# A change to a kernel

A Trainium2 kernel in raw Bass for eight cores. Each change is traced through the code before it is run; then its result is given, and at the end why.

## The inputs

From the reference program:

~~~python
D_MODEL = 1024
BATCH = 16
SEQ = 2048
DEPTH = 1
N_MEM = 256
D_CONV = D_MODEL
CONV_WIDTH = 3
FOX_HEAD_DIM = 128
FOX_HEADS = D_MODEL // FOX_HEAD_DIM
FOX_WIDTH = FOX_HEADS * FOX_HEAD_DIM
XA_HEADS = 4
XA_HEAD_DIM = D_MODEL // XA_HEADS
XA_WIDTH = XA_HEADS * XA_HEAD_DIM
D_FF = -(-8 * D_MODEL // (3 * 256)) * 256
Q_BLOCK = 128
EPS = 1e-6
IN_SPLITS = (D_CONV, D_CONV, D_CONV, FOX_WIDTH, FOX_WIDTH, FOX_WIDTH, XA_WIDTH,
             D_MODEL, D_MODEL, D_MODEL, FOX_HEADS)
IN_COLS = sum(IN_SPLITS)
def setup_inputs(seed: int = 0) -> dict:
    key = jax.random.key(seed)
    ks = jax.random.split(key, 24)
    f32 = jnp.float32
    nrm = lambda k, shape, fan: jax.random.normal(k, shape, f32) * fan ** -0.5
    gain = lambda k, shape: 1.0 + 0.02 * jax.random.normal(k, shape, f32)
    L = DEPTH
    return {
        "x": jax.random.normal(ks[0], (BATCH, SEQ, D_MODEL), f32),
        "mem": jax.random.normal(ks[1], (BATCH, N_MEM, D_MODEL), f32),
        "norm1_g": gain(ks[2], (L, D_MODEL)),
        "w_in": nrm(ks[3], (L, D_MODEL, IN_COLS), D_MODEL),
        "conv_w": nrm(ks[4], (L, CONV_WIDTH, D_CONV), CONV_WIDTH),
        "conv_b": 0.02 * jax.random.normal(ks[5], (L, D_CONV), f32),
        "fox_f_bias": 2.0 + 2.0 * jax.random.uniform(ks[6], (L, FOX_HEADS), f32),
        "fox_q_g": gain(ks[7], (L, FOX_HEAD_DIM)),
        "fox_k_g": gain(ks[8], (L, FOX_HEAD_DIM)),
        "mem_norm_g": gain(ks[9], (L, D_MODEL)),
        "w_mem_kv": nrm(ks[10], (L, D_MODEL, 2 * XA_WIDTH), D_MODEL),
        "xa_q_g": gain(ks[11], (L, XA_HEAD_DIM)),
        "xa_k_g": gain(ks[12], (L, XA_HEAD_DIM)),
        "w_br_conv": nrm(ks[13], (L, D_CONV, D_MODEL), D_CONV),
        "w_br_fox": nrm(ks[14], (L, FOX_WIDTH, D_MODEL), FOX_WIDTH),
        "w_br_xa": nrm(ks[15], (L, XA_WIDTH, D_MODEL), XA_WIDTH),
        "w_o": nrm(ks[16], (L, D_MODEL, D_MODEL), D_MODEL),
        "norm2_g": gain(ks[17], (L, D_MODEL)),
        "w_ffn_in": nrm(ks[18], (L, D_MODEL, 2 * D_FF), D_MODEL),
        "w_ffn_out": nrm(ks[19], (L, D_FF, D_MODEL), D_FF),
    }
~~~

## The kernel

This version passes the check below. Parts that the changes do not touch are left out, as marked.

~~~python
import math
from contextlib import ExitStack
import numpy as np
import concourse.bass as bass
import concourse.mybir as mybir
from concourse.bass_utils import run_bass_kernel_spmd
F32 = mybir.dt.float32
BF16 = mybir.dt.bfloat16
AF = mybir.ActivationFunctionType
ALU = mybir.AluOpType
N_CORES = 8
D = 1024
S = 2048
NB = 2
NT = S // 128
KC = D // 128
NMEM = 256
DFF = 2816
NF = DFF // 128
IN_COLS = 10248
OFF_CB, OFF_CC, OFF_CV, OFF_FQ, OFF_FK, OFF_FV, OFF_XQ, OFF_GA, OFF_GB, OFF_GC, OFF_FF = (
    0, 1024, 2048, 3072, 4096, 5120, 6144, 7168, 8192, 9216, 10240)
EPS = 1e-6
NEG = -30000.0
V_STEP = 130
V_END = 8 * NT * V_STEP
BOUNDARY_SHARE = 3.0
SCALE_FOX = 1.0 / math.sqrt(128.0)
SCALE_XA = 1.0 / 16.0
GATE_OFF = {"fox": OFF_GB, "conv": OFF_GA, "xa": OFF_GC}
FOX_BLOCKS = [(qb, j) for qb in range(4) for j in range(4 * qb + 4)]
class Engine:
    def __init__(self, e):
        self.e = e
        self.passed = {}
    def wait_ge(self, sem, value):
        if self.passed.get(id(sem), 0) < value:
            self.passed[id(sem)] = value
            self.e.wait_ge(sem, value)
def weave(main, side, every):
    out = []
    side = list(side)
    n = 0
    for chunk in main:
        out.append(chunk)
        n += 1
        if side and n % every == 0:
            out.append(side.pop(0))
    return out + side
def norm_front(i):
    return [("nsq", i), ("nln", i), ("nrs", i), ("xn", i)]
def turned_by_dma(i):
    which, b, t = i
    return which == "1" and b > 0 or which == "2" and t >= 8
def norm_back(i):
    return [("dtr", i)] if turned_by_dma(i) else [("tr", i), ("tre", i)]
def order_norm1(b):
    out = []
    for t in range(NT):
        loads_ = range(3) if t == 0 else range(t + 2, min(t + 3, NT))
        out.append([("xload", ("1", b, n)) for n in loads_] + norm_front(("1", b, t))
                   + (norm_back(("1", b, t - 1)) if t else []))
    out.append(norm_back(("1", b, NT - 1)))
    return out
def order_v(b):
    out = []
    for t in range(NT):
        out.append(([("vones", b)] if t == 0 else []) + [("mm", ("v", b, t, 0)), ("vev0", (b, t)), ("mm", ("v", b, t, 1)), ("vev1", (b, t)),
                    ("wf", (b, t))])
    return out
def order_first_head(b):
    units = [(which, T) for T in range(4) for which in (0, 1)]
    decay = {1: [("lfadd", b), ("lfexp", b), ("lfln", b)], 3: [("dz", b), ("dzev", b)],
             4: [("dc", b), ("dcev", b)], 5: [("de", b), ("deev", b), ("bias", b)]}
    out = []
    for u in range(len(units) + 1):
        chunk = []
        if u < len(units):
            k = ("kq", b, 0) + units[u]
            chunk += [("mm", k), ("sq", k)] + ([("kqn", k)] if units[u][0] == 0 else [])
        if u > 0:
            k = ("kq", b, 0) + units[u - 1]
            chunk += [("ss", k), ("rln", k), ("rs", k)] + ([("kqn", k)] if units[u - 1][0] == 1 else [])
        out.append(chunk + decay.get(u, []))
    return out
def fox_filler(b, h):
    out = []
    due = {}
    def add(key, behind):
        out.append([("part", key)])
        out.append([("mm", key)])
        for late, what in behind:
            due.setdefault(len(out) - 1 + late, []).extend(what)
    def unit(which, T):
        k = ("kq", b, h + 1, which, T)
        if which == 0:
            add(k, [(0, [("sq", k), ("kqn", k)]), (2, [("ss", k), ("rln", k), ("rs", k)])])
        else:
            add(k, [(0, [("sq", k)]), (2, [("ss", k), ("rln", k)]), (3, [("rs", k), ("kqn", k)])])
    for T in range(4):
        k = (b, h, T)
        if h < 7:
            unit(0, T)
        add(("cc",) + k, [(0, [("ccev", k)])])
        taps = [("tap2", k)], [("tap1", k)], [("tap0", k)]
        if h < 7:
            behind = [(1, taps[0]), (2, taps[1]), (3, taps[2])]
        else:
            behind = [(1, taps[0] + taps[1]), (2, taps[2])]
        add(("cv",) + k, [(0, [("uhead", k), ("umul", k)])] + behind)
        if h < 7:
            unit(1, T)
        add(("cb",) + k, [(0, [("yconv", k)])])
    for n in sorted(due):
        if n < len(out):
            out[n] = [s for s in due[n] if s[0] == "ss"] + out[n] + [s for s in due[n] if s[0] != "ss"]
        else:
            out.append(due[n])
    return out
def order_fox(b):
    seq = [(h, i) for h in range(8) for i in range(len(FOX_BLOCKS))]
    out = [[("qk", (b, 0, 0)), ("exp", (b, 0, 0)), ("qk", (b, 0, 1)), ("exp", (b, 0, 1))]]
    late = []
    for h in range(8):
        filler = fox_filler(b, h)
        share = [BOUNDARY_SHARE if j == 4 * qb + 3 else 1.0 for qb, j in FOX_BLOCKS]
        total, so_far, given = sum(share), 0.0, 0
        for i, (qb, j) in enumerate(FOX_BLOCKS):
            chunk = [("pv", (b, h, i))] + (late.pop(0) if late else [])
            if j == 4 * qb + 3:
                k = (b, h, qb)
                chunk += [("orec", k), ("onorm", k + (0,)), ("onorm", k + (1,))]
                late = [[("ytr", k), ("yfox", k)]]
            n = h * len(FOX_BLOCKS) + i + 2
            if n < len(seq):
                chunk += [("qk", (b,) + seq[n]), ("exp", (b,) + seq[n])]
            so_far += share[i]
            upto = round(len(filler) * so_far / total)
            for piece in filler[given:upto]:
                chunk += piece
            given = upto
            out.append(chunk)
    return out + late
def order_merge(b, name):
    out = []
    for f in range(KC):
        for T in range(4):
            k = (name, b, f, T)
            chunk = [("mm", ("gate",) + k), ("gsig", k), ("mm", ("proj",) + k), ("gmul", k)]
            if name != "fox":
                chunk.append(("madd", k))
            out.append(chunk)
    return out
def order_mem(b):
    out = [[("xload", ("m", b, 0)), ("xload", ("m", b, 1))], norm_front(("m", b, 0)),
           norm_front(("m", b, 1)) + norm_back(("m", b, 0)),
           norm_back(("m", b, 1))]
    for hx in range(4):
        k = [("mk", b, hx, c) for c in range(2)]
        out.append([("mm", k[0]), ("sq", k[0]), ("mm", k[1]), ("sq", k[1]), ("ss", ("mk", b, hx)),
                    ("rln", ("mk", b, hx)), ("rs", ("mk", b, hx)), ("kqn", k[0]), ("kqn", k[1])])
    for half in range(2):
        for mt in range(2):
            out.append([("mm", ("mv", b, half, mt)), ("mvev", (b, half, mt))])
    return out
def order_xa(b):
    seq = [(hx, T) for hx in range(4) for T in range(4)]
    out = []
    for n in range(len(seq) + 2):
        chunk = []
        if n < len(seq):
            hx, T = seq[n]
            for c in range(2):
                k = ("xq", b, hx, c, T)
                chunk += [("mm", k), ("sq", k)]
        if 0 <= n - 1 < len(seq):
            for mc in range(2):
                k = (b,) + seq[n - 1] + (mc,)
                chunk += [("xqk", k), ("xexp", k)]
        if n >= 2:
            k = (b,) + seq[n - 2]
            chunk += [("xl", k), ("xlln", k), ("xlrec", k)]
            for c in range(2):
                chunk += [("xpv", k + (c,)), ("yxa", k + (c,))]
        if n < len(seq):
            k = ("xq", b) + seq[n]
            chunk += [("ss", k), ("rln", k), ("rs", k)]
            chunk += [("kqn", ("xq", b, seq[n][0], c, seq[n][1])) for c in range(2)]
        out.append(chunk)
    return out
def order_wo(b):
    def mms(t):
        return [("mm", ("wo", b, t, 0)), ("mm", ("wo", b, t, 1))]
    def sums(t):
        i = ("2", b, t)
        return [("woadd", (b, t, 0)), ("woadd", (b, t, 1)), ("x1st", (b, t)), ("nsq", i), ("nln", i), ("nrs", i)]
    out = [mms(0) + mms(1) + sums(0)]
    for t in range(NT):
        chunk = []
        if t + 2 < NT:
            chunk += mms(t + 2)
        if t + 1 < NT:
            chunk += sums(t + 1)
        chunk.append(("xn", ("2", b, t)))
        if t + 5 < NT:
            chunk.append(("xload", ("2", b, t + 5)))
        if t:
            chunk += norm_back(("2", b, t - 1))
        out.append(chunk)
    out.append(norm_back(("2", b, NT - 1)))
    return out
def order_ffn_in(b, hb):
    out = []
    for f in range(NF):
        for T2 in range(2):
            k = (b, hb, f, T2)
            out.append([("mm", ("fg",) + k), ("silu", k), ("mm", ("fu",) + k), ("fmul", k)])
    return out
def order_ffn_out(b, hb):
    tiles = [(half, tl) for half in range(2) for tl in range(8)]
    out = [[("yload", (b, hb) + tiles[n]) for n in range(3)]]
    for n, tile in enumerate(tiles):
        k = (b, hb) + tile
        out.append(([("yload", (b, hb) + tiles[n + 3])] if n + 3 < len(tiles) else [])
                   + [("mm", ("fo",) + k), ("foadd", k), ("ost", k)])
    return out
def order_all():
    chunks = []
    for b in range(NB):
        if b == 0:
            n1 = order_norm1(0)
            v = order_v(0)
            chunks += n1[:3] + v[:1] + [[("cols", 0), ("colsev", 0)]] + weave(n1[3:], v[1:], 1)
        else:
            chunks += order_v(b)
        chunks += order_first_head(b) + order_fox(b)
        chunks += order_merge(b, "fox") + weave(order_merge(b, "conv"), order_mem(b), 2)
        chunks += order_xa(b) + [[("xload", ("2", b, t)) for t in range(5)]] + order_merge(b, "xa")
        wo = order_wo(b)
        chunks += wo[:10] + weave(order_ffn_in(b, 0), wo[10:], 5)
        rest = order_ffn_out(b, 0) + order_ffn_in(b, 1) + order_ffn_out(b, 1)
        chunks += weave(rest, order_norm1(b + 1), 4) if b + 1 < NB else rest
    return [step for chunk in chunks for step in chunk]
def build_program():
    nc = bass.Bass("TRN2", target_bir_lowering=False)
    def din(name, shape):
        return nc.dram_tensor(name, shape, F32, kind="ExternalInput").ap()
    x_d = din("x", [NB * S, D])
    mem_d = din("mem", [NB * NMEM, D])
    n1g_d = din("norm1_g", [1, D])
    w_in = din("w_in", [D, IN_COLS])
    conv_w_d = din("conv_w", [3, D])
    conv_b_d = din("conv_b", [1, D])
    fbias_d = din("fox_f_bias", [1, 8])
    fqg_d = din("fox_q_g", [1, 128])
    fkg_d = din("fox_k_g", [1, 128])
    mng_d = din("mem_norm_g", [1, D])
    wmkv = din("w_mem_kv", [D, 2 * D])
    xqg_d = din("xa_q_g", [1, 256])
    xkg_d = din("xa_k_g", [1, 256])
    wbr = {"conv": din("w_br_conv", [D, D]), "fox": din("w_br_fox", [D, D]), "xa": din("w_br_xa", [D, D])}
    wo_d = din("w_o", [D, D])
    n2g_d = din("norm2_g", [1, D])
    wfi = din("w_ffn_in", [D, 2 * DFF])
    wfo = din("w_ffn_out", [DFF, D])
    c_ident = din("c_ident", [128, 128])
    c_utri = din("c_utri", [128, 128])
    c_mjj = din("c_mjj", [128, 128])
    c_mjji = din("c_mjji", [128, 128])
    c_mneg = din("c_mneg", [128, 128])
    out_d = nc.dram_tensor("out", [NB * S, D], F32, kind="ExternalOutput").ap()
    steps = order_all()
    nth = {}
    per_kind = {}
    for step in steps:
        per_kind[step[0]] = per_kind.get(step[0], 0) + 1
        nth[step] = per_kind[step[0]]
    def stationary_chunks(kind, b, rest, p, src, c0):
        return {(kind, b) + rest + (p,): (8, src[:, c0 + p * 256:c0 + (p + 1) * 256])}
    chunks = {}
    for b in range(NB):
        for half in range(2):
            for kh in range(2):
                rows_, cols_ = slice(kh * 512, (kh + 1) * 512), slice(half * 512, (half + 1) * 512)
                chunks[("v", b, half, kh)] = (4, w_in[rows_, OFF_FV + half * 512:OFF_FV + (half + 1) * 512])
                chunks[("wo", b, half, kh)] = (4, wo_d[rows_, cols_])
                chunks[("mv", b, half, kh)] = (4, wmkv[rows_, D + half * 512:D + (half + 1) * 512])
            for hb in range(2):
                for kh in range(6):
                    chunks[("fo", b, hb, half, kh)] = (4 if kh < 5 else 2, wfo[kh * 512:min((kh + 1) * 512, DFF), cols_])
        for p in range(4):
            for kind, src, c0 in (("k", w_in, OFF_FK), ("q", w_in, OFF_FQ), ("cc", w_in, OFF_CC), ("cv", w_in, OFF_CV),
                                  ("cb", w_in, OFF_CB), ("mk", wmkv, 0), ("xq", w_in, OFF_XQ)):
                chunks.update(stationary_chunks(kind, b, (), p, src, c0))
            for name in ("fox", "conv", "xa"):
                chunks.update(stationary_chunks("gate", b, (name,), p, w_in, GATE_OFF[name]))
                chunks.update(stationary_chunks("proj", b, (name,), p, wbr[name], 0))
        for hb in range(2):
            for p in range(NF // 2):
                chunks.update(stationary_chunks("fg", b, (hb,), p, wfi, 0))
                chunks.update(stationary_chunks("fu", b, (hb,), p, wfi, DFF))
    def chunks_of(k):
        what = k[0]
        if what in ("v", "wo", "mv"):
            b, half = (k[1], k[2]) if what == "mv" else (k[1], k[3])
            return [(what, b, half, kh) for kh in range(2)]
        if what == "fo":
            return [k[:4] + (kh,) for kh in range(6)]
        if what == "kq":
            _, b, h, which, T = k
            return [("kq"[which], b, h // 2)]
        if what in ("xq", "mk"):
            return [k[:3]]
        if what in ("gate", "proj"):
            _, name, b, f, T = k
            return [(what, b, name, f // 2)]
        if what in ("fg", "fu"):
            return [k[:3] + (k[3] // 2,)]
        return [(what, k[1], k[2] // 2)]
    opens, closes = {}, {}
    for n, (kind, k) in enumerate(steps):
        if kind in ("part", "mm"):
            for c in chunks_of(k):
                opens.setdefault(c, n)
                closes[c] = n
    loads = sorted(opens, key=lambda c: (opens[c], chunks_of(steps[opens[c]][1]).index(c)))
    W_PLACES = [("B", i) for i in range(6)], [("U", i) for i in range(4)], [("Z", i) for i in range(5)]
    w_place, w_value, w_free = {}, {}, {}
    w_count, held = {}, {}
    for c in loads:
        what, b = c[0], c[1]
        if c == ("k", b, 0) and b:
            for place_ in W_PLACES[1]:
                held[place_] = (steps.index(("mm", ("fu", b - 1, 1, NF - 1, 1))), None)
        if c == ("fg", b, 0, 0):
            for place_ in W_PLACES[2]:
                held[place_] = (steps.index(("mm", ("proj", "xa", b, 7, 3))), None)
        allowed = (W_PLACES[1] if what in ("k", "q") else W_PLACES[0] + W_PLACES[2]
                   if what in ("fg", "fu", "fo") or what == "v" and b else W_PLACES[0])
        p = min(allowed, key=lambda x: held.get(x, (-1, None))[0])
        w_free[c] = held.get(p)
        assert w_free[c] is None or w_free[c][0] < opens[c]
        w_place[c] = p
        held[p] = (closes[c], c)
        w_count[p] = w_count.get(p, 0) + 16
        w_value[c] = w_count[p]
    place, before = {}, {}
    users = {}
    def take(step, ring, at, freed_by):
        place[step] = at
        before[step] = users.get((ring, at))
        users[(ring, at)] = freed_by
    turn = {}
    def next_of(name, of):
        turn[name] = turn.get(name, -1) + 1
        return of[turn[name] % len(of)]
    TR = 7
    mm_frees = {"v": lambda k: ("vev0", k[1:3]) if k[3] == 0 else ("vev1", k[1:3]),
                "kq": lambda k: ("kqn", k), "mk": lambda k: ("kqn", k), "xq": lambda k: ("kqn", k),
                "gate": lambda k: ("gsig", k[1:]), "proj": lambda k: ("gmul", k[1:]),
                "mv": lambda k: ("mvev", k[1:]), "cc": lambda k: ("ccev", k[1:]), "cv": lambda k: ("umul", k[1:]),
                "cb": lambda k: ("yconv", k[1:]), "wo": lambda k: ("woadd", k[1:]),
                "fg": lambda k: ("silu", k[1:]), "fu": lambda k: ("fmul", k[1:]), "fo": lambda k: ("foadd", k[1:])}
    G_RING = ("G", (5, 6, 7))
    mm_ring = {"kq": G_RING, "cc": G_RING, "cv": G_RING, "cb": G_RING, "mk": ("mk", (4, 5)), "mv": ("mk", (4, 5)),
               "wo": ("wo", (3, 4, 5, 6)), "fg": ("F", (0, 1, 2)), "fu": ("F", (0, 1, 2))}
    XA_RING = ("X", (4, 5, 6, 7))
    begun = set()
    for step in steps:
        kind, k = step
        if kind in ("part", "mm"):
            if k not in begun:
                take(("mm", k), "bank", next_of(*mm_ring.get(k[0], ("P", (0, 1, 2, 3)))), mm_frees[k[0]](k))
                begun.add(k)
        elif kind == "ss":
            ring = {"kq": ("S", (0, 1, 2)), "mk": ("mss", (6,)), "xq": XA_RING}[k[0]]
            take(step, "bank", next_of(*ring), ("rln", k))
        elif kind == "tr":
            take(step, "bank", TR, ("tre", k))
        elif kind == "wf" and k[1] == 0:
            take(step, "bank", 4, ("lfadd", k[0]))
        elif kind in ("dz", "dc", "de"):
            take(step, "bank", {"dz": 3, "dc": 3, "de": 4}[kind], (kind + "ev", k))
        elif kind == "cols":
            take(step, "bank", 5, ("colsev", 0))
        elif kind == "qk":
            take(step, "bank", next_of("S", (0, 1, 2)), ("exp", k))
        elif kind == "xqk":
            take(step, "bank", next_of(*XA_RING), ("xexp", k))
        elif kind == "xpv":
            take(step, "bank", next_of(*XA_RING), ("yxa", k))
        elif kind == "xl":
            take(step, "bank", next_of(*XA_RING), ("xlln", k))
        elif kind == "pv" and FOX_BLOCKS[k[2]][1] == 0:
            qb = FOX_BLOCKS[k[2]][0]
            take(step, "bank", 3, ("onorm", (k[0], k[1], qb, 0)))
            take(("pv2", k), "bank", 4, ("onorm", (k[0], k[1], qb, 1)))
        elif kind == "ytr":
            take(step, "bank", next_of("S", (0, 1, 2)), ("yfox", k))
        elif kind == "xload":
            if k[0] == "2":
                take(step, "xt", next_of("xt5", range(5)), ("x1st", k[1:]))
            else:
                take(step, "xt", next_of("xt3", range(3)), ("xn", k))
        elif kind == "yload":
            take(step, "yt", next_of("yt", (0, 1, 2, 3)), ("ost", k))
        elif kind == "nsq":
            take(step, "st", next_of("st", (0, 1, 2, 3)), ("xn", k))
        elif kind == "xn":
            take(step, "xnb", next_of("xnb", (0, 1)), ("dtr" if turned_by_dma(k) else "tr", k))
        elif kind == "sq":
            end = ("ss", k[:-1]) if k[0] == "mk" else ("ss", (k[0], k[1], k[2], k[4])) if k[0] == "xq" else ("ss", k)
            take(step, "sq", next_of("sq", (0, 1)), end)
        elif kind == "rln":
            end = k if k[0] == "kq" else k[:3] + (1,) + k[3:]
            if k[0] != "kq" or k[3] == 1:
                take(step, "tmp", next_of("tmp01", (0, 1)), ("kqn", end))
        elif kind == "xlln":
            take(step, "tmp", next_of("tmp23", (2, 3)), ("yxa", k + (1,)))
        elif kind == "lfadd":
            take(step, "tmp", 5, ("bias", k))
        elif kind == "orec":
            take(step, "tmp", next_of("tmp45", (4, 5)), ("ytr", k))
        elif kind == "gsig":
            take(step, "tmp", next_of("tmpg", (2, 3, 4, 5)), ("gmul", k) if k[0] == "fox" else ("madd", k))
        elif kind == "ccev":
            take(step, "tmp", 2, ("umul", k))
# ... lines 428 to 446 left out
    for step in steps:
        kind, k = step
        if kind in ("xload", "x1st"):
            s = place[step if kind == "xload" else ("xload", ("2",) + k)]
            xt_count[s] += 16
            xt_value[step] = (s, xt_count[s])
# ... lines 453 to 460 left out
    with ExitStack() as es:
        def sb(name, shape, dt):
            return es.enter_context(nc.sbuf_tensor(name, shape, dt))
        def ps(name, shape, dt):
            return es.enter_context(nc.psum_tensor(name, shape, dt))
        def semaphore(name):
            return es.enter_context(nc.semaphore(name))
        sem = {kind: semaphore("s_" + kind) for kind in per_kind if kind not in ("part", "xload", "yload", "x1st", "ost", "dtr")}
        s_dtr = [semaphore(f"dtr{i}") for i in range(2)]
        s_w = {p: semaphore(f"dw{p[0]}{p[1]}") for ps_ in W_PLACES for p in ps_}
        s_x = [semaphore(f"dx{i}") for i in range(5)]
        s_y = [semaphore(f"dy{i}") for i in range(4)]
        s_gt, s_wf = semaphore("dgt"), semaphore("dwf")
        s_consta, s_constb = semaphore("dconstA"), semaphore("dconstB")
        s_rawcols = semaphore("s_rawcols")
        s_ones, s_ident = semaphore("s_ones"), semaphore("s_ident")
        def at(kind, what):
            return sem[kind], nth[(kind, what)]
        def transposed(i):
            if turned_by_dma(i):
                s, value = dtr_value[i]
                return s_dtr[s], value
            return at("tre", i)
        regions = [sb("R0", [128, 16384], BF16), sb("R1", [128, 16384], BF16)]
        fm = [r[:].rearrange("p (a b) -> p a b", a=KC) for r in regions]
        VYC = sb("VYC", [128, V_END + 16384], BF16)
# ... lines 487 to 490 left out
        W = sb("W", [128, 6 * 2048], BF16)
# ... lines 492 to 495 left out
        pbs = [sb(f"pb{i}", [128, 512], BF16) for i in range(4)]
        sqs = [sb(f"sq{i}", [128, 512], BF16) for i in range(2)]
        us = [sb(f"u{i}", [128, 514], F32) for i in range(2)]
        sts = [sb(f"st{i}", [128, 4], F32) for i in range(4)]
# ... lines 500 to 525 left out
        def H(b):
            return fm[b % 2]
        def G(b):
            return fm[(b + 1) % 2]
        def V_tile(h, j):
            c0 = (h * NT + j) * V_STEP
            return VYC[:, c0:c0 + 129]
        def o_block(q):
            return bank[3 + q // 2][:, (q % 2) * 129:(q % 2 + 1) * 129]
        def o_pair(half):
            return bank[3 + half][:, 0:258].rearrange("p (a b) -> p a b", b=129)
        def yfox_tile(h):
            c0 = (h - 1) * NT * V_STEP
            return Q0[:] if h == 0 else VYC[:, c0:c0 + 2048]
        def yq_tile(k):
            t = tmps[place[("orec", k)]]
            return t[:, 0:256].bitcast(BF16), t[:, 256:260]
        def chunk_tile(c):
            where, i = w_place[c]
            if where == "B":
                flat = W[:, i * 2048:(i + 1) * 2048]
            elif where == "U":
                flat = regions[(c[1] + 1) % 2][:, 8192 + i * 2048:8192 + (i + 1) * 2048]
            else:
                flat = VYC[:, 22528 + i * 2048:22528 + (i + 1) * 2048]
            return flat.rearrange("p (a b) -> p a b", a=4 if c[0] in ("v", "wo", "mv", "fo") else 8)
        def col(i):
            return cols[:, i:i + 1]
        def kq_tile(b, which, h):
            s = 2 * (h % 2) + which
            return regions[(b + 1) % 2][:, s * 2048:(s + 1) * 2048]
        def key_scales(h, T):
            return key_scale[:, (h % 2) * NT + T * 4:(h % 2) * NT + T * 4 + 4]
        def xq_tile(hx):
            c0 = 8192 + (hx % 2) * 4096
            return VYC[:, c0:c0 + 4096].rearrange("p (a b) -> p a b", a=2)
        def tcols(T):
            return slice(T * 512, (T + 1) * 512)
        def norm_dst(i):
            which, b, t = i
            return (memT_v if which == "m" else H(b))[:, :, t * 128:(t + 1) * 128]
        def rms_tile(step):
            return tmps[place[step]]
        def slot_of_norm(i):
            return sts[place[("nsq", i)]]
        def tmp_of(kind, k):
            return tmps[place[(kind, k)]]
# ... lines 573 to 577 left out
        def sync_program(e):
# ... lines 579 to 581 left out
            for step in steps:
                kind, k = step
                if kind == "xload":
                    which, b, t = k
                    if gain_no[(which, b)] > n_gain:
# ... lines 587 to 609 left out
                elif kind == "dtr":
# ... lines 611 to 614 left out
                    else:
                        e.wait_ge(*at("mm", ("gate", "xa", b, 7, 3)))
                    s, value = dtr_value[k]
                    nc.sync.dma_start_transpose(out=norm_dst(k), in_=xnbs[place[("xn", k)]][:]).then_inc(s_dtr[s], 16)
# ... lines 619 to 646 left out
        def pool_program(e):
            e = Engine(e)
            for n, c in enumerate(loads):
                kcn, src = chunks[c]
                if w_free[c]:
                    e.wait_ge(*at(*steps[w_free[c][0]]))
# ... lines 653 to 660 left out
        N_CONSTB = 16 * 11
        def tensor_program(e):
            e = Engine(e)
            def group(out, pairs, s):
                n = len(pairs)
                for i, (l, r) in enumerate(pairs):
                    m = nc.tensor.matmul(out, lhsT=l, rhs=r, start=(i == 0), stop=(i == n - 1))
                m.then_inc(s, 1)
            def operands(k):
# ... lines 670 to 681 left out
                if what == "fo":
                    _, b, hb, half, tl = k
                    return [(aT_v[:, f, tl * 128:(tl + 1) * 128], ws[f // 4][:, f % 4, :], cs[f // 4])
                            for f in range(NF)]
                if what == "mk":
                    _, b, hx, c = k
                    return [(ws[0][:, kc, c * 128:(c + 1) * 128], memT_v[:, kc, :], cs[0]) for kc in range(KC)]
                if what in ("fg", "fu"):
# ... lines 690 to 693 left out
                if what == "kq":
                    _, b, f, which, T = k
                elif what == "xq":
                    _, b, hx, f, T = k
                elif what in ("gate", "proj"):
                    _, name, b, f, T = k
                else:
                    _, b, f, T = k
                if what != "proj":
                    src = [H(b)[:, kc, tcols(T)] for kc in range(KC)]
                elif name == "fox":
                    src = [yfox_tile(kc)[:, tcols(T)] for kc in range(KC)]
                else:
# ... lines 707 to 709 left out
            for step in steps:
                kind, k = step
                free = before.get(step)
                if kind in ("ss", "tr", "wf", "dz", "dc", "de", "cols", "qk", "xqk", "xpv", "xl", "pv", "ytr") and free:
                    e.wait_ge(*at(*free))
                if kind in ("part", "mm"):
                    what = k[0]
                    out = bank[place[("mm", k)]]
                    if what == "mk":
                        out = out[:, 0:NMEM]
                    pairs = operands(k)
                    first = done_of.get(k, 0)
                    end = len(pairs) // 2 if kind == "part" else len(pairs)
                    done_of[k] = end
                    if first == 0:
# ... lines 725 to 729 left out
                        elif what == "proj":
                            _, name, b, f, T = k
                            if name == "fox":
                                e.wait_ge(*at("yfox", (b, 7, T)))
                            elif name == "conv":
                                e.wait_ge(*at("yconv", (b, 7, T)))
                            else:
                                e.wait_ge(*at("yxa", (b, 3, T, 1)))
                        elif what in ("mk", "mv"):
                            e.wait_ge(*transposed(("m", k[1], 1)))
                        elif what == "wo":
                            e.wait_ge(*at("madd", ("xa", k[1], 7, k[2] // 4)))
                        elif what in ("fg", "fu"):
                            e.wait_ge(*transposed(("2", k[1], k[2] * 8 + k[4] * 4 + 3)))
                        elif what == "fo":
                            e.wait_ge(*at("fmul", (k[1], k[2], NF - 1, k[4] // 4)))
                    for i in range(first, end):
                        l, r, c = pairs[i]
                        e.wait_ge(s_w[w_place[c]], w_value[c])
                        m = nc.tensor.matmul(out, lhsT=l, rhs=r, start=(i == 0), stop=(i == len(pairs) - 1))
                    if kind == "mm":
                        m.then_inc(sem["mm"], 1)
                elif kind == "ss":
                    if k[0] == "kq":
                        tiles, n = [("sq", k)], 512
                    elif k[0] == "mk":
                        tiles, n = [("sq", k + (c,)) for c in range(2)], NMEM
                    else:
                        tiles, n = [("sq", k[:3] + (c,) + k[3:]) for c in range(2)], 512
                    e.wait_ge(s_ones, 2)
                    for tile in tiles:
                        e.wait_ge(*at(*tile))
                    if k[0] == "kq" and k[3] == 0:
                        for i in range(4):
                            m = nc.tensor.matmul(bank[place[step]][:, i:i + 1],
                                                 lhsT=sqs[place[tiles[0]]][:, i * 128:(i + 1) * 128],
                                                 rhs=ones_bf[:, 0:1], start=True, stop=True)
                        m.then_inc(sem["ss"], 1)
                        continue
                    group(bank[place[step]][:, 0:n], [(ones_bf[:], sqs[place[tile]][:, 0:n]) for tile in tiles],
                          sem["ss"])
                elif kind == "tr":
                    e.wait_ge(s_ident, 1)
# ... lines 773 to 800 left out
                elif kind == "qk":
# ... lines 802 to 805 left out
                    s = bank[place[step]]
                    e.wait_ge(*at("kqn", ("kq", b, h, 0, j // 4)))
                    e.wait_ge(*at("kqn", ("kq", b, h, 1, qb)))
                    m = nc.tensor.matmul(s[:, c0:512], lhsT=kq_tile(b, 0, h)[:, j * 128:(j + 1) * 128],
                                         rhs=kq_tile(b, 1, h)[:, qb * 512 + c0:(qb + 1) * 512], start=True, stop=(r < 0))
# ... lines 811 to 835 left out
                elif kind == "xqk":
                    b, hx, T, mc = k
                    e.wait_ge(*at("kqn", ("mk", b, hx, 1)))
                    e.wait_ge(*at("kqn", ("xq", b, hx, 1, T)))
                    group(bank[place[step]], [(xa_kT[:, 2 * hx + c, mc * 128:(mc + 1) * 128],
                                               xq_tile(hx)[:, c, tcols(T)]) for c in range(2)], sem["xqk"])
                elif kind == "xl":
                    b, hx, T = k
                    e.wait_ge(*at("xexp", k + (1,)))
                    group(bank[place[step]], [(ones_bf[:], pbs[place[("xexp", k + (mc,))]][:]) for mc in range(2)],
                          sem["xl"])
                elif kind == "xpv":
                    b, hx, T, c = k
                    f = 2 * hx + c
                    e.wait_ge(*at("mvev", (b, 1, 1)))
                    e.wait_ge(*at("xexp", (b, hx, T, 1)))
                    group(bank[place[step]], [(xa_V[:, mc, f * 128:(f + 1) * 128],
                                               pbs[place[("xexp", (b, hx, T, mc))]][:]) for mc in range(2)],
                          sem["xpv"])
        def scalar_program(e):
# ... lines 856 to 867 left out
            for step in steps:
                kind, k = step
                free = before.get(step)
                if kind == "nsq":
                    st = slot_of_norm(k)
                    s, value = xt_value[("xload", k)]
                    if k[0] == "2":
                        e.wait_ge(*at("woadd", k[1:] + (1,)))
# ... lines 876 to 892 left out
                elif kind == "tre":
                    which, b, t = k
                    e.wait_ge(*at("tr", k))
                    if which == "2":
                        e.wait_ge(*at("mm", ("gate", "xa", b, 7, 3)))
                    elif which == "m":
                        e.wait_ge(*at("mm", ("proj", "fox", b, 7, 3)))
                    act(out=norm_dst(k), in_=bank_tr[:], func=AF.Copy).then_inc(sem["tre"], 1)
                elif kind == "vev0":
# ... lines 902 to 915 left out
                elif kind == "dzev":
                    e.wait_ge(*at("dz", k))
                    act(out=tmp_of("lfadd", k)[:, 128:256], in_=bank[3][:, 0:128], func=AF.Copy).then_inc(
                        sem["dzev"], 1)
                elif kind == "sq":
                    n = NMEM if k[0] == "mk" else 512
                    e.wait_ge(*at("mm", k))
                    if free:
                        e.wait_ge(*at(*free))
                    act(out=sqs[place[step]][:, 0:n], in_=bank[place[("mm", k)]][:, 0:n], func=AF.Square).then_inc(
                        sem["sq"], 1)
                elif kind == "rln":
                    n = NMEM if k[0] == "mk" else 512
                    e.wait_ge(*at("ss", k))
                    if free:
                        e.wait_ge(*at(*free))
                    if k[0] == "kq" and k[3] == 0:
                        _, b, h, _, T = k
                        if h >= 2 or b:
                            e.wait_ge(*at("exp", (b, h - 2, 39) if h >= 2 else (b - 1, h + 6, 39)))
                        act(out=key_scales(h, T), in_=bank[place[("ss", k)]][:, 0:4], func=AF.Ln, scale=1.0 / 128,
                            bias=EPS).then_inc(sem["rln"], 1)
                        continue
                    act(out=tmps[place[step]][:, 0:n], in_=bank[place[("ss", k)]][:, 0:n], func=AF.Ln,
                        scale=1.0 / 128 if k[0] == "kq" else 1.0 / 256, bias=EPS).then_inc(sem["rln"], 1)
                elif kind == "rs":
                    n = NMEM if k[0] == "mk" else 512
                    e.wait_ge(*at("rln", k))
                    if k[0] == "kq" and k[3] == 0:
                        t = key_scales(k[2], k[4])
                        act(out=t, in_=t, func=AF.Exp, scale=-0.5).then_inc(sem["rs"], 1)
                        continue
                    t = tmp_of("rln", k)
                    act(out=t[:, 0:n], in_=t[:, 0:n], func=AF.Exp, scale=-0.5).then_inc(sem["rs"], 1)
                elif kind == "exp":
                    b, h, i = k
# ... lines 952 to 954 left out
                    e.wait_ge(*at("qk", k))
                    e.wait_ge(*at("rs", ("kq", b, h, 0, j // 4)))
                    if free:
                        e.wait_ge(*at(*free))
# ... lines 959 to 1000 left out
        def vector_program(e):
# ... lines 1002 to 1006 left out
            for step in steps:
                kind, k = step
                free = before.get(step)
                if kind == "xn":
                    which, b, t = k
                    s, value = xt_value[("xload", k)]
                    e.wait_ge(s_gt, 16 * gain_no[(which, b)])
                    e.wait_ge(*at("nrs", k))
# ... lines 1015 to 1033 left out
                    nc.vector.tensor_copy(out=v_out[:, t, 4:8, 0:128], in_=bank[place[("mm", ("v", b, t, 1))]].rearrange(
                        "p (h c) -> p h c", h=4)).then_inc(sem["vev1"], 1)
# ... lines 1036 to 1060 left out
                elif kind == "bias":
# ... lines 1062 to 1072 left out
                    m.then_inc(sem["bias"], 1)
                elif kind == "kqn":
                    what = k[0]
                    e.wait_ge(*at("colsev", 0))
                    if what == "kq":
                        _, b, h, which, T = k
                        r = ("rln", k)
                        dst, g, n = kq_tile(b, which, h)[:, tcols(T)], col(38), 512
                        if h >= 2:
                            e.wait_ge(*at("qk", (b, h - 2, 39)))
                        elif b:
                            e.wait_ge(*at("mm", ("fu", b - 1, 1, NF - 1, 1)))
                    elif what == "mk":
                        _, b, hx, c = k
                        r = ("rln", k[:3])
                        dst, g, n = xa_kT[:, 2 * hx + c, :], col(36 + c), NMEM
                        e.wait_ge(*at("mm", ("proj", "fox", b, 7, 3)))
                    else:
                        _, b, hx, c, T = k
                        r = ("rln", ("xq", b, hx, T))
                        dst, g, n = xq_tile(hx)[:, c, tcols(T)], col(34 + c), 512
                        if hx >= 2:
                            e.wait_ge(*at("xqk", (b, hx - 2, 3, 1)))
                        else:
                            e.wait_ge(*at("mm", ("proj", "fox", b, 7, 3)))
                    if what == "kq" and which == 0:
                        e.wait_ge(*at("mm", k))
                        e.wait_ge(*at("sq", k))
                        nc.vector.tensor_copy(out=dst, in_=bank[place[("mm", k)]]).then_inc(sem["kqn"], 1)
                        continue
                    e.wait_ge(sem["rs"], nth[("rs", r[1])])
                    nc.vector.scalar_tensor_tensor(out=dst, in0=bank[place[("mm", k)]][:, 0:n], scalar=g,
                                                   in1=tmps[place[r]][:, 0:n], op0=ALU.mult, op1=ALU.mult).then_inc(
                        sem["kqn"], 1)
                elif kind == "orec":
                    b, h, qb = k
# ... lines 1109 to 1130 left out
                elif kind == "gmul":
# ... lines 1132 to 1135 left out
                    e.wait_ge(*at("mm", ("proj",) + k))
                    if name == "fox":
                        e.wait_ge(*at("qk", (b, 7, 39)))
                        e.wait_ge(*at("mm", ("kq", b, 7, 1, 3)))
                    dst = G(b)[:, f, tcols(T)] if name == "fox" else sg[:]
                    nc.vector.tensor_tensor(out=dst, in0=pr, in1=sg[:], op=ALU.mult).then_inc(sem["gmul"], 1)
                elif kind == "madd":
                    name, b, f, T = k
                    m = G(b)[:, f, tcols(T)]
                    e.wait_ge(*at("gmul", k))
                    if name == "xa":
                        e.wait_ge(*at("madd", ("conv", b, f, T)))
                    nc.vector.tensor_tensor(out=m, in0=tmp_of("gsig", k)[:], in1=m, op=ALU.add).then_inc(
                        sem["madd"], 1)
# ... lines 1150 to 1166 left out
                    nc.vector.tensor_tensor(out=us[T % 2][:, 2:514], in0=bank[place[("mm", ("cv",) + k)]],
                                            in1=tmp_of("ccev", k)[:], op=ALU.mult).then_inc(sem["umul"], 1)
# ... lines 1169 to 1189 left out
                    nc.vector.tensor_tensor(out=yc_v[:, f, tcols(T)], in0=bank[place[("mm", ("cb",) + k)]],
                                            in1=tmp_of("tap2", k)[:], op=ALU.mult).then_inc(sem["yconv"], 1)
                elif kind == "yxa":
                    b, hx, T, c = k
                    e.wait_ge(*at("xlrec", k[:3]))
                    e.wait_ge(*at("xpv", k))
                    e.wait_ge(*at("mm", ("proj", "conv", b, 7, 3)))
                    nc.vector.tensor_tensor(out=yc_v[:, 2 * hx + c, tcols(T)], in0=bank[place[("xpv", k)]],
                                            in1=tmp_of("xlln", k[:3])[:], op=ALU.mult).then_inc(sem["yxa"], 1)
                elif kind == "woadd":
                    b, t, half = k
                    s, value = xt_value[("xload", ("2", b, t))]
                    e.wait_ge(s_x[s], value)
                    e.wait_ge(*at("mm", ("wo",) + k))
                    x = xts[s][:, half * 512:(half + 1) * 512]
                    nc.vector.tensor_tensor(out=x, in0=bank[place[("mm", ("wo",) + k)]], in1=x, op=ALU.add).then_inc(
                        sem["woadd"], 1)
                elif kind == "fmul":
# ... lines 1208 to 1212 left out
                    else:
                        e.wait_ge(*at("mm", ("proj", "xa", b, 7, 3)))
                    nc.vector.tensor_tensor(out=aT_v[:, f, T2 * 512:(T2 + 1) * 512],
                                            in0=bank[place[("mm", ("fu",) + k)]], in1=tmp_of("silu", k)[:],
# ... lines 1217 to 1222 left out
                    nc.vector.tensor_tensor(out=x, in0=bank[place[("mm", ("fo",) + k)]], in1=x, op=ALU.add).then_inc(
                        sem["foadd"], 1)
        with nc.Block() as block:
            @block.sync
            def _(e):
                sync_program(e)
            @block.scalar
            def _(e):
                scalar_program(e)
            @block.vector
            def _(e):
                vector_program(e)
            @block.tensor
            def _(e):
                tensor_program(e)
            @block.gpsimd
            def _(e):
                pool_program(e)
    return nc
_NC_CACHE = {}
def _consts():
    ident = np.eye(128, dtype=np.float32)
    s = np.arange(128)
    utri = (s[:, None] <= s[None, :]).astype(np.float32)
    j = s // 8
    h = s % 8
    same_h = h[:, None] == h[None, :]
    mjj = (same_h & (j[:, None] < j[None, :])).astype(np.float32)
    mjji = (same_h & (j[:, None] <= j[None, :])).astype(np.float32)
    mneg = np.where(s[:, None] > s[None, :], NEG, 0.0).astype(np.float32)
    return {"c_ident": ident, "c_utri": utri, "c_mjj": mjj, "c_mjji": mjji, "c_mneg": mneg}
def kernel(**inputs):
# ... lines 1255 to 1282 left out
    for c in range(N_CORES):
        m = dict(shared)
        m["x"] = np.ascontiguousarray(x[NB * c:NB * (c + 1)].reshape(NB * S, D))
        m["mem"] = np.ascontiguousarray(mem[NB * c:NB * (c + 1)].reshape(NB * NMEM, D))
        in_maps.append(m)
    res = run_bass_kernel_spmd(nc, in_maps, core_ids=list(range(N_CORES)))
    out = np.concatenate([np.asarray(r["out"]).reshape(NB, S, D) for r in res.results], axis=0)
    return out.astype(np.float32)
~~~

## The check

Each version is built for the chip and then run in the instruction-level simulator with its race detector on. The run must end, and the outputs must be finite and agree with the reference within bounds. A version can fail by a data race, a semaphore race, a deadlock, NaN or inf, wrong values, a read of memory that it has not written, or a refusal by the build. The simulator fills memory that was never written with NaN and refuses most reads of bytes that still belong to an earlier tile.

## Change 1, to the kernel above

~~~diff
--- before.py
+++ after.py
@@ -152,27 +152,29 @@
             out.append(chunk)
     return out
 def order_mem(b):
-    out = [[("xload", ("m", b, 0)), ("xload", ("m", b, 1))], norm_front(("m", b, 0)),
-           norm_front(("m", b, 1)) + norm_back(("m", b, 0)),
-           norm_back(("m", b, 1))]
+    i = [("m", b, t) for t in range(2)]
+    out = [norm_front(i[0]), norm_front(i[1]), norm_back(i[0]), norm_back(i[1])]
     for hx in range(4):
         k = [("mk", b, hx, c) for c in range(2)]
-        out.append([("mm", k[0]), ("sq", k[0]), ("mm", k[1]), ("sq", k[1]), ("ss", ("mk", b, hx)),
-                    ("rln", ("mk", b, hx)), ("rs", ("mk", b, hx)), ("kqn", k[0]), ("kqn", k[1])])
+        out.append([("mm", k[0]), ("sq", k[0]), ("mm", k[1]), ("sq", k[1])])
+        out.append([("ss", ("mk", b, hx)), ("rln", ("mk", b, hx)), ("rs", ("mk", b, hx)),
+                    ("kqn", k[0]), ("kqn", k[1])])
     for half in range(2):
         for mt in range(2):
             out.append([("mm", ("mv", b, half, mt)), ("mvev", (b, half, mt))])
     return out
+def xq_products(b, hx, T):
+    return [step for c in range(2) for step in (("mm", ("xq", b, hx, c, T)), ("sq", ("xq", b, hx, c, T)))]
+def xq_norm(b, hx, T):
+    k = ("xq", b, hx, T)
+    return [("ss", k), ("rln", k), ("rs", k)] + [("kqn", ("xq", b, hx, c, T)) for c in range(2)]
 def order_xa(b):
     seq = [(hx, T) for hx in range(4) for T in range(4)]
     out = []
-    for n in range(len(seq) + 2):
+    for n in range(1, len(seq) + 2):
         chunk = []
         if n < len(seq):
-            hx, T = seq[n]
-            for c in range(2):
-                k = ("xq", b, hx, c, T)
-                chunk += [("mm", k), ("sq", k)]
+            chunk += xq_products(b, *seq[n])
         if 0 <= n - 1 < len(seq):
             for mc in range(2):
                 k = (b,) + seq[n - 1] + (mc,)
@@ -183,9 +185,7 @@
             for c in range(2):
                 chunk += [("xpv", k + (c,)), ("yxa", k + (c,))]
         if n < len(seq):
-            k = ("xq", b) + seq[n]
-            chunk += [("ss", k), ("rln", k), ("rs", k)]
-            chunk += [("kqn", ("xq", b, seq[n][0], c, seq[n][1])) for c in range(2)]
+            chunk += xq_norm(b, *seq[n])
         out.append(chunk)
     return out
 def order_wo(b):
@@ -234,8 +234,13 @@
         else:
             chunks += order_v(b)
         chunks += order_first_head(b) + order_fox(b)
-        chunks += order_merge(b, "fox") + weave(order_merge(b, "conv"), order_mem(b), 2)
-        chunks += order_xa(b) + [[("xload", ("2", b, t)) for t in range(5)]] + order_merge(b, "xa")
+        merge = order_merge(b, "fox")
+        chunks += merge[:28] + [[("xload", ("m", b, 0)), ("xload", ("m", b, 1))]] + merge[28:]
+        merge = order_merge(b, "conv")
+        chunks += weave(merge[:28], order_mem(b), 1) + weave(merge[28:], [xq_products(b, 0, 0), xq_norm(b, 0, 0)], 1)
+        xa, merge = order_xa(b), order_merge(b, "xa")
+        chunks += xa[:-2] + merge[:1] + xa[-2:-1] + merge[1:2] + xa[-1:]
+        chunks += [[("xload", ("2", b, t)) for t in range(5)]] + merge[2:]
         wo = order_wo(b)
         chunks += wo[:10] + weave(order_ffn_in(b, 0), wo[10:], 5)
         rest = order_ffn_out(b, 0) + order_ffn_in(b, 1) + order_ffn_out(b, 1)
~~~

### Trace

1. The diff by hunk.
 - `order_mem`: the two memory `xload` steps leave it; each `mk` head splits into two chunks (products and squares, then `ss`, `rln`, `rs`, `kqn`). Banks 4, 5 (ring `mk`), 6 (`mss`), tiles `sqs`, `tmps` 0 and 1.
 - `xq_products`, `xq_norm`: new helpers with the same step names.
 - `order_xa`: starts at n = 1; unit (0,0) products and norm leave it.
 - `order_all`: memory loads go into the fox merge after 28 chunks; `order_mem` is woven into conv merge chunks 0..27 at one per chunk; xq (0,0) is woven into the last four; the last two xa chunks interleave with xa merge chunks 0 and 1; the five "2" loads move behind merge[1].

2. Does every step still occur exactly once? `order_mem` has 4 + 8 + 4 = 16 chunks, so `weave(merge[:28], ..., 1)` places them after conv chunks 0..15. `order_merge` has 32 chunks; the last four take products after 28 and norm after 29. `order_xa` yields n = 1..17, 17 chunks; `xa[:-2]` is n = 1..15, `xa[-2:-1]` is n = 16, `xa[-1:]` is n = 17. Merge pieces 0, 1 and 2.. cover 32. Nothing is lost or doubled, so `nth` stays one to one.

3. Memory loads earlier: ring `xt3`, slots 0..2, freed by `("xn", k)`. Users before: norm1 of the batch in b = 0, whose `xn` came long before. For b = 1, slots 0..4 were used by "2" loads in batch 0 and freed by `x1st`, then norm1 loads for b = 1 follow through slots 0..2. `take` keys on ("xt", slot), so the last user is the one recorded. The loads remain before `norm_front(("m", ...))`. The sync queue handles steps in order; an earlier load waits on earlier `xn`. The `gain_no` test at `xload` may load gain m into a shared gain tile; those sync lines are left out. The wait there would be on the previous gain's readers, which are earlier steps (norm1's `xn`). In batch 0 order at the fox merge, every norm1 `xn` is behind. That closes on order.

4. Norm of m: `tr` uses bank 7, `tre` waits `("mm", ("proj","fox",b,7,3))`, which precedes the conv merge in the steps. The `xn` write uses `xnb`, with tr of the former user. `norm_back` of m is PE. Fine: in the new order nsq, ..., xn for 0 and 1 come before tr 0 and tr 1; `xnb` has two slots, so tile 1 does not need tile 0's slot. Bank 7's users via `tr`: tr 1 waits tre 0. Its earlier user in G_RING (5, 6, 7) is recorded by `users`.

5. Bank sharing: conv gate and proj use ring "P" (0..3). `mk` uses 4, 5; `mss` 6; `mv` 4, 5. No overlap with P. Each bank has a single tracked user, taken in step order, so switching rings is covered by `before`. `mm` reads `before` for `("mm", k)` in left-out lines 725-729, unchanged.

6. The `mk` chunk split: c = 0 and c = 1 take banks 4 and 5; sq tiles 0 and 1, both freed by `ss`. Next head's `mm` waits `kqn` of the earlier head. Between the halves sits one conv chunk: gate mm, gsig, proj mm, gmul, madd. Does a conv chunk use `sq` or `tmps` 0/1? gsig uses 2..5, so no. `rln` for mk takes `tmp01`, freed by `kqn` of c = 1.

7. xq (0,0) in the conv merge: its `mm` reads `H(b)`, and its ring is "P", since `mm_ring` has no "xq". P banks 0..3 rotate through gate and proj. Products take two banks: after conv chunk 28, xq c0 and c1 take two banks, freed by `kqn` which comes after chunk 29. Chunk 29's gate and proj take the other two. Does anything take xq's banks before `xq_norm`? Counting: chunk 28 uses p, p+1; xq p+2, p+3; chunk 29 p, p+1; xq_norm issued; chunk 30 gate takes p+2 and waits `kqn` c0, already behind it in the steps. No cycle.

8. xq `ss` uses XA_RING (4,5,6,7); first is bank 4. Its last user is `mv`, freed by `mvev`, all after conv chunk 15. Good. `sq` tiles: two, freed by `ss`. Good.

9. `kqn` for xq writes `xq_tile(0)`, VYC columns 8192..12288, in the conv merge. The wait is `("mm", ("proj","fox",b,7,3))` for hx < 2. What else lives there? V and yfox tiles: `yfox_tile(h)` for h ≥ 1 starts at (h-1)*2080, up to 6*2080+2048 = 14528, read by fox proj only, so covered. `yc_v` sits in an unprinted place; V_END = 16640, plus 16384 = 33024, so yc plausibly spans from V_END. Z places 22528.. to 32768 overlap that region. xq_tile(1) ends at 16384, below V_END. `memT_v`, `xa_kT` and `xa_V` are unprinted; each write already waited on proj fox. They had to coexist with xq_tile during xa and with conv's merge in the passing order.

10. Which tile does the earlier xq use meet? xq_tile(0) for hx = 0 is next written at hx = 2 after `xqk (b,0,3,1)`. memT is read by `mk`/`mv`, finished by chunk 15; if memT overlapped xq_tile(0), the old order had `kqn` xq waiting only on proj fox, on vector, with no wait on the `mv` products. But `kqn` follows `rs`, `ss`, its own `sq` and its own `mm`, and PE finishes matmuls in program order, so xq's `mm` count covers every `mv` as before.

11. `yxa` waits `proj conv 7,3`; conv reads yc. yxa steps start in xa after conv. Fine. The xa proj in merge[0], merge[1]: it waits `at("yxa", (b, 3, T, 1))`. Merge chunk 0 is f = 0, T = 0: yxa (3,0,1) is unit 12, done at n = 14. Chunk 1 is T = 1: unit 13, at n = 15. Chunk 2, T = 2: unit 14 at n = 16; chunk 3, T = 3: unit 15 at n = 17. Sequence: xa n ≤ 15, merge[0], n = 16, merge[1], n = 17, then merge[2]. Every wait precedes its user. proj's reads over all 8 f of columns T: yxa of heads 0..3 for T come earlier on vector, counted in order.

12. tmps conflict: `xlln` uses `tmp23` (2, 3), freed by `yxa` c = 1; `gsig` uses `tmpg` (2,3,4,5), freed by `madd`. Does a gsig between n = 15 and n = 16 take a slot held by an xlln? Within each xa chunk, xlln is taken and its `yxa` both are in the same chunk, so at chunk ends none is held. `gsig` waits `before`; its printed lines are absent, but the ring is step-tracked. `xlln` at n = 16 may now follow a gsig in slot 2 or 3, freed by `madd`. Does the `xlln` handler wait on `free`? The lines 959-1000 are left out. In the old order its predecessor was itself a conv-merge gsig (`madd`) for the first uses, so the record needs the same generic wait, and slots repeat between xlln's.

13. Is a `madd` for xa a possible blocker? It waits `madd conv`, behind it. `xexp` uses pb slots, unaffected. XA_RING's banks against P banks: merge[0], merge[1] use 0..3, xq's last products done.

14. The weights: what about `W_PLACES`, six B slots? `opens`/`closes` are recomputed and `w_free[c][0] < opens[c]` is asserted. Conv gate and proj chunk pairs (f//2) hold two; per order_mem `mk` p = hx one; `mv` two per half; maximum 4. Near conv's end: gate, proj, xq p = 0: xq chunk ("xq", b, 0) opens at conv 28 and closes at T = 3 hx = 0. At the xa merge start: gate xa 0, proj xa 0 and xq 3 coexist; fine. The min picks the lowest closing, but it includes future closings: six slots with at most four or five live always leave a past one.

15. Pool order: `loads` sorts by opening step, and each load waits for `steps[w_free][..]`. A kind that frees is always "mm", so PE order covers it. The load of a later chunk waits on an earlier closing than its opening, so no cycle.
 The hold for Z at ("fg", b, 0, 0) waits `mm proj xa 7,3`, and U at the previous ffn; both still come first.

16. The moved "2" loads: `xt5` slots 0..4, freed by `x1st`. Former users: m loads in slots by `xt3`, freed by `xn`. In the sync queue they are after the m loads. Gain for "2": an `xload` check could wait on `("xn", ("m", b, 1))`, done long before.
 For b = 1, m loads at fox merge chunk 28 follow norm1's.

17. The `dtr` condition waits `mm gate xa 7,3` and `tre` for "2" the same; H(b) is read by xq earlier, in PE order. The conv merge's interplay with yc: `umul`, `yconv` unaffected. `wo` chunk, unchanged.

18. ScalarE order: `sq` for xq waits `mm`, then gsig chunk 29; `rln` waits `ss`, which waits `sq`. PE order: xq mm c0, c1, gate 29, proj 29, ss. Proj 29 waits its bank's free gmul 28, which needs gsig 28 before. `mm` for xq c1 waits on its bank p+3's former user, chunk 27's gmul. No cycle.

19. mk `ss` at bank 6: in chunk order the next head's ss waits rln of the former. First user's predecessor is from fox's G_RING or earlier; kq/cc/cv/cb evacuations are behind.

20. Weighing: every moved step keeps its names and follows the step its waits name; the slot records are rebuilt from the new order. The riskiest new access is `kqn` of xq (0,0) writing VYC 8192.. during the conv merge, closed by `e.wait_ge(*at("mm", ("proj", "fox", b, 7, 3)))` and its own `mm` in PE order. Next is gsig/xlln sharing tmps 2 and 3, where the unseen `xlln` lines leave some doubt. The forecast is a pass.

Verdict before the run: it passes the check (chance of passing: 83 in 100).

### Result

The version passed the check. It also gave the right result on a Trainium2 chip.

## Why change 1 passed

A near version deadlocked:

~~~text
DeadlockException: Deadlock detected!
simulate(): machine quiescent with 5 timeline(s) still parked — deadlock:
  Core 0: PE waits for DVE, DVE waits for ACT, ACT waits for PE.
  Core 0: PE is stuck at I-16029 (EventSemaphore, just before kernel.py:754): s_kqn (Sem114) is 72 and must be >= 73. DVE I-7371 (TensorScalarPtr, kernel.py:1109) would add 1, but comes 6 instructions after I-7365, where DVE is stuck; 135 more instructions would add to it.
[cut]
~~~

From that version to this one:

~~~diff
--- before.py
+++ after.py
@@ -238,5 +238,5 @@
         chunks += merge[:28] + [[("xload", ("m", b, 0)), ("xload", ("m", b, 1))]] + merge[28:]
         merge = order_merge(b, "conv")
-        chunks += weave(merge[:26], order_mem(b), 1) + weave(merge[26:], [xq_products(b, 0, 0), xq_norm(b, 0, 0)], 2)
+        chunks += weave(merge[:28], order_mem(b), 1) + weave(merge[28:], [xq_products(b, 0, 0), xq_norm(b, 0, 0)], 1)
         xa, merge = order_xa(b), order_merge(b, "xa")
         chunks += xa[:-2] + merge[:1] + xa[-2:-1] + merge[1:2] + xa[-1:]
~~~

The narrow place is the four-bank ring `("P", (0, 1, 2, 3))`, the default of `mm_ring.get`, shared by `xq`, `gate` and `proj` products. The rule comes from the code: `mm_frees` releases an `xq` bank only at its `kqn`, so fewer than three ring takes may stand between `xq_products` and `xq_norm`.

The right line is `weave(merge[28:], [xq_products(b, 0, 0), xq_norm(b, 0, 0)], 1)`. The order is conv chunk 28, the products (two banks), chunk 29 (the other two banks), the norm, then chunk 30, whose gate takes the first `xq` bank after its `kqn`.

With `merge[26:]` and 2, the products follow chunk 27 and the norm follows chunk 29. Chunk 28 fills the other two banks, and chunk 29's gate needs the bank of `xq` c = 0, whose `kqn` comes later.

The message fits. Batch 0 has 64 `kq` and 8 `mk` `kqn` steps, 72 in all; the 73rd is that `kqn`, and 208 − 73 = 135 remain. PE waits for it. ACT likely waits at chunk 29's `gsig` for that gate, and DVE likely at chunk 29's `gmul`, ahead of the `kqn`.

The trace in hindsight. Step 7 decided it: it counted the four P banks through chunk 30, and step 18 followed the PE and ScalarE order without a cycle.

Step 8 is false at "all after conv chunk 15": the four `mv` chunks follow conv chunks 12, 13, 14 and 15; the closure stands. Step 16 is false at "Former users: m loads in slots by `xt3`": the m loads hold only slots 1 and 2 (turns 16, 17 and 34, 35); slot 0 last held a norm1 tile. Step 14 is false at "gate xa 0, proj xa 0 and xq 3 coexist": the last `xq` product is issued at n = 15, ahead of `merge[0]`, so `xq` 3 is already closed there; fewer places are live and the closure stands. Step 4 is false for batch 1 at "with tr of the former user": the norm1 tiles there are turned by DMA, so `dtr` frees their `xnb` slots. Step 9 is false for `memT_v` at "had to coexist with xq_tile during xa": its last readers, the `mv` products, stood in the conv merge in the old order too; step 10 covers that case.

Steps 3, 5 and 12 rested on left-out lines, and step 9 guessed where `yc_v` lies. The passing run settles these doubts for this order. Step 20 ranked the VYC write above the bank ring, where the near version broke.

To carry over. When a product group and the step that frees its PSUM banks are woven apart into a stream on the same bank ring, count the ring's takes between them; if a take reaches a bank whose freeing step comes later in the order and needs work queued behind that take, the in-order engines deadlock.
